# A change to a kernel

A Trainium2 kernel in raw Bass. Each change is traced through the code before it is run; then its result is given, and at the end why.

## The inputs

From the reference program:

~~~python
D_MODEL = 2048
BATCH = 1
SEQ = 256
DEPTH = 2
N_EVEN = (DEPTH + 1) // 2
N_ODD = DEPTH // 2
N_MEM = 256
ROPE_THETA = 500000.0
ROT_FRAC = 4
EPS = 1e-6
Q_BLOCK = 128
MLA_HEADS = 8
MLA_Q_RANK = 512
MLA_KV_RANK = 256
MLA_NOPE = 128
MLA_ROPE = 64
MLA_V = 128
MOBA_HEADS = 8
MOBA_DH = 128
MOBA_BLOCK = 256
MOBA_TOPK = 3
MOBA_QCHUNK = 32
SWA_HEADS = 16
SWA_KV_HEADS = 2
SWA_DH = 64
SWA_WINDOW = 128
DIL_HEADS = 6
DIL_DH = 128
DIL_PATTERNS = ((128, 1), (512, 4), (2048, 16))
MEM_HEADS = 4
MEM_DH = 128
MEMQ_W = MEM_HEADS * MEM_DH
EVEN_VW = MLA_HEADS * MLA_V + MOBA_HEADS * MOBA_DH + MEMQ_W
EVEN_SPLITS = (MLA_Q_RANK, MLA_KV_RANK, MLA_ROPE, 3 * MOBA_HEADS * MOBA_DH, MEMQ_W, EVEN_VW)
EVEN_IN = sum(EVEN_SPLITS)
ODD_VW = SWA_HEADS * SWA_DH + DIL_HEADS * DIL_DH + MEMQ_W
ODD_SPLITS = ((SWA_HEADS + 2 * SWA_KV_HEADS) * SWA_DH, 3 * DIL_HEADS * DIL_DH, MEMQ_W, ODD_VW)
ODD_IN = sum(ODD_SPLITS)
GRID_W = 64
CTX_LEN = 256
N_MIXERS = 2
N_LRU = (DEPTH + 1) // 2
def setup_inputs(seed=0):
    out = dict(first_inputs(seed))
    for name, value in second_inputs(seed + 1).items():
        if name != "x":
            out[name + "_2"] = value
    return out
def setup_inputs(seed=0):
    import zlib
    import numpy as np
    out = dict(_drawn_inputs(seed))
    spreads = {}
    factors = {'ev_norm_g': 8.0,
     'ev_q_norm_g': 8.0,
     'ev_kv_norm_g': 8.0,
     'ev_mem_norm_g': 8.0,
     'od_norm_g': 8.0,
     'od_sinks': 33.362,
     'od_mem_norm_g': 8.0,
     'final_norm_g': 2.807,
     'lru_conv_b_2': 3.117,
     'lru_gate_b_2': 25.695,
     'att_q_norm_2': 8.0,
     'att_k_norm_2': 8.0,
     'att_lambda_2': 6.981,
     'att_subln_2': 4.822}
    for name, (base, spread) in spreads.items():
        noise = np.random.default_rng([zlib.crc32(name.encode()), seed]).standard_normal(out[name].shape)
        drawn = base * np.exp(spread * noise) if base else spread * noise
        out[name] = __import__('jax').numpy.asarray(drawn.astype(out[name].dtype))
    for name, factor in factors.items():
        out[name] = (out[name] * factor).astype(out[name].dtype)
    return out
~~~

## The kernel

This version passes the check below. Parts that the changes do not touch are left out, as marked.

~~~python
import math
from contextlib import ExitStack
import numpy as np
import concourse.bass as bass
from concourse import mybir
F32 = mybir.dt.float32
F32R = mybir.dt.float32r
ACT = mybir.ActivationFunctionType
ALU = mybir.AluOpType
AX = mybir.AxisListType.X
P = 128
SEQ = 256
# ... lines 13 to 17 left out
MLA_HEADS, MLA_QR, MLA_KVR, NOPE, ROPE, MLA_DV = 8, 512, 256, 128, 64, 128
# ... lines 19 to 22 left out
EV_CKV = MLA_QR
EV_KPE = EV_CKV + MLA_KVR
EV_LAT = EV_KPE + ROPE
# ... lines 26 to 40 left out
OD_IN = OD_GATE + OD_VW
EV_QA = EV_QKV
EV_KVA = EV_QA + MLA_HEADS * (NOPE + ROPE)
ATT_HEADS, ATT_DH = 16, 64
GROUPS = 4
LRU_C = 8.0
LAM_INIT = 0.8 - 0.6 * math.exp(-0.3 * 1)
CHUNK = 512
SLOTS = 8
HIS = 4
UNIT = 2 * CHUNK
# ... lines 52 to 102 left out
for _t, _tile in enumerate(VECTORS):
# ... lines 104 to 114 left out
    def s_at(self, tt, kt=0):
# ... lines 116 to 160 left out
def lay_turns(first, plan, units):
    turns, at = [], 0
    for j, (heads, i, counts, pairs) in enumerate(plan):
# ... lines 164 to 227 left out
POS = {unit: at for at, unit in enumerate(RING)}
# ... lines 229 to 233 left out
SPLIT_BEFORE = []
_made = [0, 0]
for _name, _u in RING:
    SPLIT_BEFORE.append(sum(_made))
    if _name in ("mod", "gate_mod", "host_mod"):
        LO_BY.append(None)
        continue
    _pool = _name == "lru_in" and _u < 8 or shared_lo(_name, _u)
    LO_BY.append((_pool, _made[_pool]))
    _made[_pool] += 1
SPLIT_UNITS = [U for U, by in enumerate(LO_BY) if by is not None]
AHEAD = 5
MEM_PIECES = ((0, 256), (256, 512), (512, 1024), (1024, 1536), (1536, 2048))
MEM_BEFORE = {0: 0, 1: 1, 2: 2, 4: 3, 6: 4}
# ... lines 248 to 253 stand in the diff
    n = ATT_SPLIT * ((i if isinstance(i, int) else 0) + 1) + u
    return POS["att_in", n] if n < ATT_SPLIT * GROUPS else POS["att_out", n - ATT_SPLIT * GROUPS]
def used_by(U):
    return 2 if U + 1 < len(RING) and RING[U + 1][0] in ("gate_mod", "host_mod") else 1
def split_behind(U):
    return min(SPLIT_BEFORE[U + 1] + HIS, SPLIT_BEFORE[U + AHEAD + 1])
CHUNK_UNITS = {"uq": 2, "ukv": 1, "ev_out": 10, "od_out": 9}
def units_of(stage):
    return CHUNK_UNITS.get(stage, 8)
def multiplied(stage, c):
    return max(POS[stage, u] for u in range(c * units_of(stage), (c + 1) * units_of(stage))) + 1
def unit_width(stage, u):
    if stage == "ev_a" and u >= 8:
        return 2 * (EV_LAT - EV_CKV)
    return 2 * (OD_IN % CHUNK) if stage == "od_c" else UNIT
# ... lines 269 to 272 left out
for _g, _chunk in enumerate(EVICTED):
# ... lines 274 to 313 left out
YT = [("ev", p, 4 + j % 4) for j, p in enumerate((8, 9))] + [("ev", p, 2 + p % 2) for p in (4, 5, 6, 7)] + [("ev", p, 6 + p % 2) for p in range(4)] \
    + [("od", p, (0, 4, 5, 2, 4, 5, 2, 4, 5)[p]) for p in range(9)]
YT_AT = {(layer, p): j for j, (layer, p, _) in enumerate(YT)}
# ... lines 317 to 322 left out
def build(nc, t, consts, out):
    ctx = ExitStack()
    with ctx:
        def sb(name, shape, dtype=F32, owner=ctx):
            return owner.enter_context(nc.sbuf_tensor(name, shape, dtype))
        def sem(name):
            return ctx.enter_context(nc.semaphore(name))
        GROWS = nc.dram_tensor("gate_rows", [3, D], F32).ap()
        PS = ctx.enter_context(nc.psum_tensor("ps", [P, 8, CHUNK], F32))
        X = sb("x_res", [P, TT, D])
        CST = sb("consts", [P, NCONST_ALL])
        GT = sb("vectors_t", [P, VEC_COL[-1]])
        CS = sb("cond_t", [P, 2 * KT + 32])
        SEL = sb("row_sums", [P, 1])
        MODT = sb("mod_t", [P, 2, 48, 2])
        BC = sb("bcast", [P, 272])
        ST = sb("stats", [P, 9, 4])
        HS = sb("head_stats", [P, 2, 16])
# ... lines 341 to 347 stand in the diff
            with ExitStack() as start:
                MEMB = sb("mem_rows", [P, TT * D], owner=start)
                M1H = sb("mem_hi", [P, KT * SEQ], F32R, owner=start)
                M1L = sb("mem_lo", [P, KT * SEQ], F32R, owner=start)
                GRB = sb("vector_rows", [P, 4 * P], owner=start)
            HB = sb("proj", [P, 12800], owner=first)
            ATH = sb("act_hi", [P, 22 * SEQ], F32R, owner=first)
            ATL = sb("act_lo", [P, 22 * SEQ], F32R, owner=first)
            AR = sb("arena", [P, 5120], owner=first)
            CSTA = sb("consts_first", [P, NCONST - NCONST_ALL], owner=first)
# ... lines 358 to 373 stand in the diff
                return CST[:, at:at + width]
            return CSTA[:, at - NCONST_ALL:at - NCONST_ALL + width]
        def vec(name, k=0, n=1):
            return GT[:, VEC_AT[name] + k:VEC_AT[name] + k + n]
        def at(v, i=None, per=0):
            return v if i is None else i * per + v
        def carve(buf, first, parts):
            views = []
            for n in parts:
# ... lines 383 to 388 left out
        HE = HB[:, 0:TT * EV_W].rearrange("p (t c) -> p t c", c=EV_W)
        HO = HB[:, 0:TT * OD_IN].rearrange("p (t c) -> p t c", c=OD_IN)
        MEMX = MEMB[:].rearrange("p (t d) -> p t d", t=TT)
        GR = GRB[:].rearrange("p (v c) -> p v c", c=P)
        HQ = AR[:, 0:TT * EV_LAT].rearrange("p (t c) -> p t c", c=EV_LAT)
# ... lines 394 to 402 left out
        S = a_s.rearrange("p (a c) -> p a c", a=2)
# ... lines 404 to 407 left out
        XN, CN, CX = (BUF[:, j * TT * D:(j + 1) * TT * D].rearrange("p (t d) -> p t d", t=TT) for j in range(3))
        FG = BUF[:, 12288:12288 + D]
        TMP_B = BUF[:, 14336:16384].rearrange("p (j c) -> p j c", j=4)
        YL = BUF[:, 0:KT * 2 * SEQ].rearrange("p (k s) -> p k s", s=2 * SEQ)
        l_xc, l_gw, l_ri, SG, l_hs, LAF, LWF = carve(BUF, 8192, (1024, 1024, 2048, 512, 1024, 1024, 1024))
# ... lines 413 to 424 left out
        SQX, SQL, SQC, SQG = (SC[:, j:j + 8].rearrange("p (t c) -> p t c", t=TT) for j in (72, 56, 64, 80))
        XG, JUNK_C = XN, BUF[:, 16384:16384 + CHUNK]
        MSC = SC[:, 440:504]
        G_LAT, G_CTX, G_ATT = BUF[:, 12288:14336], BUF[:, 14336:16384], BUF[:, 0:D]
        TMP_G = G_LAT.rearrange("p (j c) -> p j c", j=4)
        XCH, XCL = GX[:, 0:CHUNK], GX[:, CHUNK:2 * CHUNK]
        GWH = GX[:, 2 * CHUNK:3 * CHUNK].rearrange("p (j d) -> p j d", j=4)
        d_qk, d_v, d_g, d_y, d_qkt, d_e, d_pt, d_os = carve(BUF, 0, (3072, 2048, 1024, 4096, 3072, 2048, 1024, 1024))
        RQK = d_qk.rearrange("p (t c) -> p t c", t=6)
# ... lines 434 to 440 stand in the diff
        HACC = (BUF[:, 0:2 * CHUNK].rearrange("p (w c) -> p w c", w=2), BUF[:, 6144:6144 + 2 * CHUNK].rearrange("p (w c) -> p w c", w=2))
        GACC = d_y[:, 3 * 1024:3 * 1024 + CHUNK]
        DSQ = BUF[:, 13312:16384]
        DT1, DT2 = d_qkt[:, 0:512], d_qkt[:, 512:1024]
        DS48, DS8 = SC[:, 0:48], SC[:, 48:56]
        DYH, DYL = FTH[:, :, 0:SEQ], FTL[:, :, 0:SEQ]
        s_mem = [sem(f"mem_landed{q}") for q in range(len(MEM_PIECES))]
        s_warm = sem("warm_operand_zeroed")
        s_first_rows, s_second_rows = sem("first_vector_rows_loaded"), sem("second_vector_rows_loaded")
        s_const, s_consta, s_rows, s_x, s_bc, s_ctx, s_fg, s_cx2, s_out = map(sem, (
            "const_loaded", "first_const_loaded", "vector_rows_loaded", "x_loaded", "bcast_loaded",
            "ctx_loaded", "final_g_loaded", "ctx_loaded_again", "out_stored"))
        s_w = [sem(f"weights_landed{j}") for j in range(SLOTS)]
        s_hi, s_lo, s_lop, s_wused = map(sem, ("weights_hi", "weights_lo_by_vector", "weights_lo_by_gpsimd", "weight_units_used"))
        s_vt, s_vec, s_cond, s_cs, s_cz = map(sem, ("vectors_transposed", "vectors_ready", "cond_hi", "cond_ready", "cond_spaced"))
        s_sq, s_sqc, s_ms, s_rt, s_rs = map(sem, ("squares_summed", "chunk_squares_summed", "mean_square", "root_taken", "rstd_ready"))
        s_xn, s_xt, s_tmp, s_xh, s_xl = map(sem, ("rows_normalized", "rows_transposed", "features_scaled", "features_hi", "features_lo"))
        s_gd, s_ge, s_rh, s_re = map(sem, ("chunk_first_tile_done", "chunk_evicted", "residual_gated", "residual_added"))
        s_rope, s_kpe, s_kpt = map(sem, ("rope_done", "kpe_transposed", "kpe_ready"))
        s_kd, s_kdt, s_kts, s_t1, s_qk, s_sc, s_sm, s_mx, s_ex, s_pt, s_pe, s_o, s_rl, s_ys, s_yt, s_yh, s_ye = map(sem, (
# ... lines 461 to 463 left out
        s_sk, s_sk2, s_l2 = map(sem, ("sink_shifted", "sink_max", "sink_added"))
        s_mods, s_modt, s_modd, s_msc = map(sem, ("mod_rows_ready", "mod_summed", "mod_ready", "mod_scale_ready"))
        s_gm, s_gsum = map(sem, ("gate_mod_step", "gate_summed"))
        s_hm, s_hs, s_hcol = map(sem, ("hosted_mod_step", "hosted_mod_summed", "hosted_mod_ready"))
        s_dve = sem("vector_step")
        s_lam, s_exl, s_ltab, s_xg, s_xn0, s_xn1 = map(sem, (
            "lru_decay_ready", "lru_exp_ready", "lru_table_ready", "x_times_final_g", "rows0_chunk_normalized", "rows1_chunk_normalized"))
        SQUARED = np.cumsum([2, 2, 4, 2, 2]).tolist()
        s_gw = [sem(f"gate_weights_landed{b}") for b in range(2)]
        s_ri = sem("last_gates_taken")
        s_gxh, s_gxl = map(sem, ("gate_operands_hi", "gate_operands_lo"))
        s_cv, s_xc, s_gt, s_sg, s_gs, s_ab, s_w2a, s_w2, s_sqr, s_ix, s_b, s_sn, s_hsum, s_y, s_bv = map(sem, (
            "lru_conv_tap", "lru_conv", "lru_gates", "lru_sigmoids", "lru_silu", "lru_a", "lru_a2", "lru_1ma2", "lru_sqrt",
            "lru_ix", "lru_b", "lru_scan", "lru_sum", "lru_y", "lru_block_vectors"))
        s_yhi, s_ylo = map(sem, ("y_hi", "y_lo"))
        s_gst, s_gbr, s_gcol = map(sem, ("gate_columns_stored", "gate_rows_loaded", "gate_columns_ready"))
        s_dqe, s_dstep, s_tstep, s_pstep, s_dm, s_dp0, s_qn = map(sem, (
            "diff_chunk_evicted", "diff_head_step", "diff_tail_step", "diff_prep_step", "diff_qk_ms", "diff_qk_root", "diff_qk_normal"))
        s_e1, s_e2, s_e3, s_e4, s_e5, s_e8, s_e9, s_e10, s_e11, s_oe = map(sem, (
            "diff_qk_transposed", "diff_qk_ready", "diff_scores", "diff_max", "diff_exp", "diff_weights",
# ... lines 484 to 489 stand in the diff
        OUT_UNITS = ([(c, u) for c in range(2) for u in range(OUT_AHEAD)] + [(c, u) for c in range(2) for u in range(OUT_AHEAD, 8)]
                     + [(c, u) for c in range(2, 4) for u in range(8)])
        OUT_DONE = [max(j for j, unit in enumerate(OUT_UNITS) if unit[0] == c) + 1 for c in range(4)]
        OUT_FILL = ((0, 1), (2,), (3,), (4,), (5,), (6,), (7,), (8, 9))
        block = ctx.enter_context(nc.Block())
        def landed(U, i=None, per=0):
            return at(16 * (U // SLOTS + 1), i, 16 * per // SLOTS)
        def lo_made(U, i=None, per=0, turns=0):
            pool, before = LO_BY[U]
            per = ATT_SPLIT if per == ATT_RING else per
            return s_lop if pool else s_lo, at(before + 1 - turns * per, i, per)
        def raw_free(U, i=None, per=0, turns=0):
            return s_wused, at(U + 1 - turns * per, i, per)
        @block.sync
        def _(sp):
            sp.dma_start(ident, consts[:, 0:P]).then_inc(s_const, 16)
            def unit(U, w, k0, nk, col, n, i=None, per=0):
                dst = raw(U, nk * n).rearrange("p (k n) -> p k n", k=nk)
                cols = col if i is None else sp.snap(col)
                if U + per >= SLOTS:
                    back = U + per - SLOTS
# ... lines 511 to 513 left out
                src = w.rearrange("(k p) n -> p k n", p=P)[:, k0:k0 + nk, bass.ds(cols, n)]
                sp.dma_start(dst, src).then_inc(s_w[U % SLOTS], 16)
# ... lines 516 to 529 left out
            for U, (stage, u) in enumerate(RING[:FIRST_LOOPED]):
                if U in MEM_BEFORE:
                    n = MEM_BEFORE[U]
                    cols = slice(*MEM_PIECES[n])
                    sp.dma_start(MEMX[:, :, cols], mem[:, :, cols]).then_inc(s_mem[n], 16)
                weights(U, stage, u)
                if U == 7:
                    for v, tile in enumerate(VECTORS[1:], 1):
# ... lines 538 to 551 left out
                if U in (10, 12):
                    half = slice((U - 10) * CHUNK, (U - 8) * CHUNK)
                    sp.dma_start(X[:, :, half], t["x"].rearrange("b (t p) d -> p (b t) d", p=P)[:, :, half]).then_inc(s_x, 16)
# ... lines 555 to 559 left out
            def lru_units(i):
                loop = i is not None
                for b in range(2):
                    n = sp.snap(i * 2 + b) if loop else b
                    for part in range(2):
                        for half in range(2):
                            U = UNIT0["lru_in"] + b * 4 + part * 2 + half
                            unit(U, lw, half * 8, 8, i * 256 + (part * D + b * P) if loop else part * D + b * P, P, i, 8 if loop else 0)
# ... lines 568 to 597 left out
            with sp.Fori(1, GROUPS) as i:
                att_units(i)
            for j, (c, u) in enumerate(OUT_UNITS[:16]):
                if j == 6:
                    sp.wait_ge(s_modd, N_ROUND)
                    sp.wait_ge(s_gcol, GROUPS - 1)
# ... lines 604 to 609 left out
            for c in range(4):
                cols = slice(c * CHUNK, (c + 1) * CHUNK)
                if c < 3:
                    sp.wait_ge(s_re, RES0["att_out"] + c + 1)
                    sp.dma_start(ov[:, :, cols], X[:, :, cols]).then_inc(s_out, 16)
                else:
                    for tt in range(TT):
                        sp.wait_ge(s_re, RES0["att_out"] + 4 + tt)
                        sp.dma_start(ov[:, tt, cols], X[:, tt, cols]).then_inc(s_out, 16)
            sp.wait_ge(s_out, 80)
        @block.tensor
        def _(pe):
            def split_ready(U, i=None, per=0):
                pe.wait_ge(*lo_made(U, i, per))
            def multiply(U, k0, nk, kt, n, tiles, x, i=None, per=0, hold=None, order=None, tile_done=None):
# ... lines 625 to 630 left out
                for m, bank in tiles:
                    if hold is not None and m in hold:
                        pe.wait_ge(*hold[m])
                    for k in range(k0, k0 + nk):
                        xh, xl = x(k, m)
                        for j, (a, w) in enumerate(((xh, wh), (xh, wl), (xl, wh))):
# ... lines 637 to 644 left out
            def xt(k, m):
                cols = slice(k * SEQ + m * P, k * SEQ + (m + 1) * P)
                return ATH[:, cols], ATL[:, cols]
# ... lines 648 to 681 left out
            def features_ready(ahead=0):
                pe.wait_ge(s_xl, fills[0] - ahead)
            MB = 3
            def fill_mod(u):
# ... lines 686 to 691 left out
                pe.wait_ge(s_w[U % SLOTS], landed(U))
# ... lines 693 to 817 left out
            def mem1(k, m):
                cols = slice(k * SEQ + m * P, k * SEQ + (m + 1) * P)
                return M1H[:, cols], M1L[:, cols]
# ... lines 821 to 825 left out
            for u in range(8):
# ... lines 827 to 833 left out
                if u == 4:
                    pe.wait_ge(s_rows, S_ROWS)
                    for v, rows in enumerate(VEC_ROWS[1:], 1):
# ... lines 837 to 941 left out
            def lru_first(part, half, lat):
                U = UNIT0["lru_in"] + part * 2 + half
                split_ready(U)
                if not lat:
                    pe.wait_ge(s_xl, FEATURES_CTX + (4 if half else 8))
# ... lines 947 to 950 left out
                tokens = slice(lat * SEQ, (lat + 1) * SEQ)
                for k in range(8):
                    kk = half * 8 + k
                    if lat:
                        pe.wait_ge(s_xl, FEATURES_CTX + 8 + kk // 2 + 1)
                    for j, (W, x) in enumerate(((high(U), FTH), (high(U), FTL), (low(U), FTH))):
# ... lines 957 to 976 left out
            def lru_gates(b, i=None):
# ... lines 978 to 980 left out
                for j in range(4):
                    for k, (W, x) in enumerate(((GWH, XCH), (GWH, XCL), (GWL, XCH))):
                        mm = pe.matmul(PS[:, 4 + j, :], W[:, j, :], x, start=(k == 0), stop=(k == 2))
                mm.then_inc(s_gt, 1)
            def lru_products(b, i=None):
                n = lambda plus: at(b + plus, i, 2)
                pe.wait_ge(s_xc, n(1))
                for part in range(2):
                    if part:
                        pe.wait_ge(s_gs, n(1))
                    for half in range(2):
                        U = UNIT0["lru_in"] + b * 4 + part * 2 + half
# ... lines 993 to 996 left out
                        for k in range(8):
                            w = slice(k * P, (k + 1) * P)
                            kk = half * 8 + k
                            for j, (W, x) in enumerate(((high(U), FTH), (high(U), FTL), (low(U), FTH))):
# ... lines 1001 to 1045 left out
                multiply(POS["lru_out", 32 + u], 2 * u, 2, KT, CHUNK, [(0, 0), (1, 1)], ft, hold={1: (s_hcol, 2)} if u == 0 else None)
                for j in LAT_BEHIND.get(u, ()):
                    to_features(tiles_of(XN), j, 1, lat_normal)
            def wait(s, value):
                if not isinstance(value, int) or value > 0:
                    pe.wait_ge(s, value)
            def att_unit(i, u):
                part, v = divmod(u, 8)
                hold = None
                first = isinstance(i, int) and i < 0
# ... lines 1056 to 1062 stand in the diff
                        hold = {0: (s_re, RES0["att_out"]) if first else (s_dqe, i * 4 + 4), 2: (s_dqe, i * 4 + 5)}
                elif part == 2:
                    tiles = [(m, 4 + m) for m in range(4)]
                    if v == 0 and not first:
                        hold = {0: (s_e5, i * 8 + 8), 2: (s_e10, i * 8 + 8), 3: (s_oe, i * 8 + 8)}
                else:
                    tiles = [(2, 0), (3, 1)]
                    if v == 0:
                        pe.wait_ge(s_dqe, i * 4 + 6)
                if isinstance(i, int):
                    multiply(att_at(i, u), 2 * v, 2, KT, CHUNK, tiles, ft, hold=hold)
                else:
                    multiply(att_at(i, u), 2 * v, 2, KT, CHUNK, tiles, ft, i, ATT_RING, hold)
            def qk_transposes(i, j):
                if j == 0:
# ... lines 1078 to 1084 stand in the diff
                    mm = pe.transpose(PS[:, 3, tt * P:(tt + 1) * P], RQK[:, 4 + tt, j * P:(j + 1) * P], ident)
                mm.then_inc(s_e1, 1)
            def scores(i, s, ahead=0):
                j, tt = divmod(s, 2)
                if s == 0:
                    pe.wait_ge(s_dqe, i * 4 + (4 * ahead + 3))
# ... lines 1091 to 1100 stand in the diff
                if s >= 1:
                    pe.wait_ge(s_e10, i * 8 + s)
                for kt in range(4):
                    mm = pe.transpose(PS[:, 6, kt * P:(kt + 1) * P], DE[:, s % 2, 0, kt * P:(kt + 1) * P], ident)
                mm.then_inc(s_e9, 1)
            def weights_values(i, s):
                pe.wait_ge(s_e10, i * 8 + (s + 1))
                if s >= 1:
                    pe.wait_ge(s_oe, i * 8 + s)
# ... lines 1110 to 1164 left out
            with pe.Fori(0, GROUPS - 2) as i:
                heads_behind(i)
            heads_behind(GROUPS - 2)
# ... lines 1168 to 1171 left out
                if c == 0:
                    pe.wait_ge(s_ylo, KT + 2 * u + 2)
                multiply(UNIT0["att_out"] + j, 2 * u, 2, KT, CHUNK, [(m, 2 * ((c + 1) % 2) + m) for m in range(TT)], att_y,
                         tile_done=s_gd if j == len(OUT_UNITS) - 1 else None)
            last = GROUPS - 1
            for s in range(8):
                if s < 7:
                    scores(last, s + 1)
                if s:
# ... lines 1181 to 1187 stand in the diff
                    if n == 0:
                        weights_transposes(last, s)
            weights_values(last, 7)
            for j in range(OUT_FILL[7][-1] + 1, 2 * OUT_AHEAD - 1):
                out_unit(j)
            pe.wait_ge(s_oe, 8 * GROUPS)
            for q in range(2):
                pe.wait_ge(s_oy, GROUPS + q)
                for j in range(2 * q, 2 * q + 2):
# ... lines 1197 to 1206 left out
        def _(act):
# ... lines 1208 to 1211 left out
            def hi(U, n=UNIT, i=None, per=0):
                act.wait_ge(s_w[U % SLOTS], landed(U, i, per))
                if SPLIT_BEFORE[U] >= HIS:
                    act.wait_ge(s_wused, at(SPLIT_UNITS[SPLIT_BEFORE[U] - HIS] + 1, i, per))
                act.copy(high(U, n), raw(U, n)).then_inc(s_hi, 1)
            def his(stage, units, n=UNIT, i=None, per=0):
# ... lines 1218 to 1229 left out
            def squares(r, rows, junk):
                for j, row in enumerate(rows):
# ... lines 1232 to 1254 left out
            def evict(stage, c):
                act.wait_ge(s_gd, EVICTED.index((stage, c)) + 1)
                r, j0, n, silu = {"mkv0": 0, "mkv1": 0, "ev_a": 1, "ev_b": 1, "uq": 2, "ukv": 2, "od_b": 3, "od_c": 3}[stage], 0, CHUNK, False
                cols = slice(c * CHUNK, (c + 1) * CHUNK)
                if stage in ("mkv0", "mkv1"):
                    rows = MKV[:, 0 if stage == "mkv0" else 1]
                elif stage == "ev_a":
                    rows, cols, n = HQ, slice(EV_CKV, EV_LAT) if c else slice(0, MLA_QR), EV_LAT - EV_CKV if c else MLA_QR
                elif stage == "ev_b":
                    rows, silu = HE, c >= EV_GATE // CHUNK
                elif stage == "uq":
                    rows, cols = HE, slice(EV_QA + c * CHUNK, EV_QA + (c + 1) * CHUNK)
                elif stage == "ukv":
                    rows, j0, cols = HE, 2, slice(EV_KVA + c * CHUNK, EV_KVA + (c + 1) * CHUNK)
                elif stage == "od_b":
                    rows, silu = HO, c >= OD_GATE // CHUNK
                else:
                    rows, silu, n, cols = HO, True, OD_IN % CHUNK, slice(OD_IN // CHUNK * CHUNK, OD_IN)
                if stage in ("uq", "od_b"):
                    act.wait_ge(s_rs, r + 1)
                for m in range(TT):
                    if m:
                        act.wait_ge(s_wused, multiplied(stage, c))
                    act.activation(rows[:, m, cols], PS[:, BANKS[stage, c][m], 0:n], ACT.Silu if silu else ACT.Copy,
# ... lines 1279 to 1285 left out
            def y_hi_of(layer, p):
                j = YT_AT[layer, p]
                act.wait_ge(s_yt, j + 1)
                act.copy(ATH[:, 2 * p * SEQ:(2 * p + 2) * SEQ], PS[:, YT[j][2], :]).then_inc(s_yh, 1)
            def head_turn(turn):
                h, n0 = turn.heads, 2 * turn.number
                for a in range(1 if h.pair else 2):
                    act.wait_ge(s_t1, n0 + a + (2 if h.pair else 1))
                    w = SEQ if h.pair else 2 * SEQ
                    ins = act.copy(QKT[:, a, 0:w], PS[:, 4 + a, 0:w])
                    if h is MLA:
                        ins = act.copy(QRT[0:ROPE, a, 0:SEQ], PS[0:ROPE, 6 + a, 0:SEQ])
# ... lines 1298 to 1374 left out
            for j, (first, end) in enumerate(((0, MLA_QR), (0, MLA_QR), (EV_CKV, EV_KPE), (EV_CKV, EV_KPE))):
# ... lines 1376 to 1412 left out
            act.copy(a_kt, PS[:, 5, :]).then_inc(s_kts, 1)
# ... lines 1414 to 1422 left out
            O = SPLIT_BEFORE[UNIT0["od_out"]]
            hi_to(O + 13)
            act.wait_ge(s_ctx, 16)
            squares(4, token_tiles(CX), BUF[:, 14336:16384])
# ... lines 1427 to 1457 left out
            def rows1_normalized(c):
                cols = slice(c * CHUNK, (c + 1) * CHUNK)
                act.activation(XN[:, 1, cols], XG[:, 1, cols], ACT.Copy, scale=ST[:, 5, 3:4]).then_inc(s_xn1, 1)
# ... lines 1461 to 1469 left out
            def y_hi(first, count, dest, src):
                for k in range(first, first + count):
                    act.copy(dest[:, k, :], src[:, k, :]).then_inc(s_yhi, 1)
            def gate_hi(m, b, loaded):
                act.wait_ge(s_gw[b], loaded)
                act.copy(GWH, GW[:, b, :, :]).then_inc(s_gxh, 1)
                act.wait_ge(s_xc, m(3))
                act.copy(XCH, XC[:, b, :, :].rearrange("p c s -> p (c s)")).then_inc(s_gxh, 1)
            def lru_block(b, ahead, i=None):
# ... lines 1479 to 1491 left out
                for u in range(early):
                    hi(ahead + u, UNIT, i, 8)
                act.wait_ge(s_w2, n(1))
                act.activation(LWF, LWF, ACT.Sqrt, scale=-1.0).then_inc(s_sqr, 1)
                for u in range(early, 4 if i is not None else 3):
                    if u == 2:
                        gate_hi(lambda plus: n(plus + 1), (b + 1) % 2, 64 * (KT // 2) if i is None else i * 64 + 64 * (1 + b))
                    hi(ahead + u, UNIT, i, 8)
# ... lines 1500 to 1538 left out
            def lru_squares(c):
                act.wait_ge(s_re, RES0["lru_out"] + c + 1)
                chunk_squares(X, SQL, c, BUF[:, 7680:8192])
                chunk_squares(CX, SQC, c, BUF[:, 7680:8192])
# ... lines 1543 to 1549 left out
            chunk_squares(X, SQL, 3, BUF[:, 7680:8192])
# ... lines 1551 to 1563 left out
            chunk_squares(CX, SQC, 3, BUF[:, 7680:8192])
            his("att_in", [4])
            root(8, 2)
            def att_hi(i, units):
                for u in units:
                    hi(att_at(i, u), UNIT, None if isinstance(i, int) else i, ATT_RING)
            def take_chunk(i, part, dest, tiles, bank, silu=False):
# ... lines 1571 to 1574 left out
                for m in range(tiles):
                    ins = act.activation(dest[:, m, :], PS[:, bank + m, :], ACT.Silu) if silu else act.copy(dest[:, m, :], PS[:, bank + m, :])
                ins.then_inc(s_dqe, 1)
            def exponentials(i, s, ahead=0):
                act.wait_ge(s_e4, i * 8 + (8 * ahead + s + 1))
# ... lines 1580 to 1583 left out
            def weights_out(i, s):
                act.wait_ge(s_e9, i * 8 + (s + 1))
                act.copy(DPT[:, s % 2, :], PS[:, 6, :]).then_inc(s_e10, 1)
            def outputs_root(i):
                act.wait_ge(s_om, i + 1)
                act.activation(DS8, DS8, ACT.Sqrt).then_inc(s_or, 1)
            def outputs_out(i, bank):
                act.wait_ge(s_dyt, i + 1)
                for j in range(2):
                    y = DYT[:, 4 * i + 2 * j:4 * i + 2 * j + 2, :] if isinstance(i, int) else DYT[:, bass.ds(i * 4 + 2 * j, 2), :]
                    ins = act.copy(y, PS[:, bank + j, :].rearrange("p (k s) -> p k s", k=2))
# ... lines 1595 to 1602 stand in the diff
                if heads:
                    outputs_root(i)
                att_hi(i, [21, 22, 23])
                act.wait_ge(s_dm, i + 2)
                act.activation(DS48, DS48, ACT.Sqrt).then_inc(s_dp0, 1)
                att_hi(i, range(24, 28))
                if heads:
                    outputs_out(i, 2)
                take_chunk(i, 2, RV, 4, 4)
# ... lines 1612 to 1615 left out
                if tail:
                    act.wait_ge(s_dye, GROUPS - 1)
# ... lines 1618 to 1648 left out
            with act.Fori(0, GROUPS - 2) as i:
                heads_behind(i)
            heads_behind(GROUPS - 2, True)
            last = GROUPS - 1
            def output_squares(s):
                act.wait_ge(s_oe, last * 8 + s + 1)
                g = s % 2 * 4 + s // 2
                act.activation(BUF[:, D:D + P], OS[:, s % 2, s // 2 * P:(s // 2 + 1) * P], ACT.Square, accum_out=DS8[:, g:g + 1]).then_inc(s_osq, 1)
            for s in range(8):
                if s:
                    his("att_out", [j + 4 for j in OUT_FILL[s - 1]])
                if s < 7:
                    exponentials(last, s + 1)
                if s == 1:
                    take_chunk(last, 3, RG, 2, 0, silu=True)
                weights_out(last, s)
# ... lines 1665 to 1671 stand in the diff
            output_squares(7)
            act.wait_ge(s_osq, 8)
            outputs_root(last)
            his("att_out", range(OUT_FILL[7][1] + 4, 2 * OUT_AHEAD + 3))
            for q in range(2):
                k = 2 * OUT_AHEAD + 2 * q
                act.wait_ge(s_dyt, GROUPS + q)
                act.copy(DYH[:, k:k + 2, :], PS[:, 6 + q, :].rearrange("p (k s) -> p k s", k=2)).then_inc(s_yhi, 2)
            his("att_out", [2 * OUT_AHEAD + 3])
# ... lines 1681 to 1683 left out
        def _(dve):
# ... lines 1685 to 1689 left out
            def lo(U, n=UNIT, i=None, per=0):
                dve.wait_ge(s_hi, at(SPLIT_BEFORE[U] + 1, i, ATT_SPLIT if per == ATT_RING else per))
                dve.tensor_tensor(out=low(U, n), in0=raw(U, n), in1=high(U, n).bitcast(F32),
                                  op=ALU.subtract).then_inc(s_lo, 1)
            def los(stage, units, n=UNIT, i=None, per=0):
# ... lines 1695 to 1719 left out
            def split_features(dest_hi, dest_lo, tmp, first=0, count=8, off=0):
                for j in range(first, first + count):
# ... lines 1722 to 1729 left out
                    dve.tensor_tensor(out=dest_lo(j + off), in0=src, in1=h.bitcast(F32), op=ALU.subtract).then_inc(s_xl, 1)
            def rope(name, x, table, rot, lead):
                tab = const(table).rearrange("p (t z c) -> p t z c", t=TT, z=2)
                half = rot // 2
# ... lines 1734 to 1743 left out
                for tt in range(TT):
                    v = x(tt)
                    dve.tensor_tensor(out=ra, in0=v, in1=wide(0, tt, 0, rot), op=ALU.mult)
                    dve.tensor_tensor(out=part(rb, 0, half), in0=part(v, half, rot), in1=wide(1, tt, 0, half), op=ALU.mult)
                    link(dve.tensor_tensor(out=part(rb, half, rot), in0=part(v, 0, half), in1=wide(1, tt, half, rot), op=ALU.mult))
# ... lines 1749 to 1761 left out
            def mod_columns(r, bank=3):
# ... lines 1763 to 1766 left out
                cols = MODT[:, layer, 4 * c:4 * c + 4 * n, :]
                parts = PS[:, bank, :].rearrange("p (b g q) -> p b g q", b=4, g=4)
                for w in range(2):
                    ins = dve.tensor_reduce(cols[:, :, w].rearrange("p (s b) -> p s b", b=4),
                                            parts[:, :, :, w:2 * n:2].rearrange("p b g s -> p s b g"), AX, ALU.add)
                link(ins)
                dve.tensor_tensor(out=cols, in0=cols, in1=GT[:, first:first + 4 * n].unsqueeze(2).to_broadcast([P, 4 * n, 2]),
                                  op=ALU.add).then_inc(s_modd, 1)
            def ropes_behind(stage, u):
                heads = lambda H, first, end, c: (lambda tt: H[:, tt, first:end].rearrange("p (h c) -> p h c", c=c))
                if (stage, u) in (("ev_b", 8 * 4 + 1), ("ev_b", 8 * 5 + 1)):
                    half = u // 8 - 4
                    dve.wait_ge(s_ge, evicted("ev_b", 2 + half))
                    rope(f"moba{half}", lambda tt: HE[:, tt, 0:2048].rearrange("p (z h c) -> p z h c", z=2, c=DH)[:, :, 4 * half:4 * half + 4, 0:32],
# ... lines 1781 to 1807 left out
            def y_lo_of(layer, p):
                j = YT_AT[layer, p]
                cols = slice(2 * p * SEQ, (2 * p + 2) * SEQ)
                dve.wait_ge(s_yh, j + 1)
                dve.tensor_tensor(out=ATL[:, cols], in0=PS[:, YT[j][2], :], in1=ATH[:, cols].bitcast(F32), op=ALU.subtract).then_inc(s_ye, 1)
            def head_turn(turn):
# ... lines 1814 to 1816 left out
                for a in range(2):
# ... lines 1818 to 1831 left out
                    if h.pair:
# ... lines 1833 to 1838 left out
                        ins = dve.tensor_tensor(out=SN[:, a, :], in0=NM[:, a, :], in1=nsink, op=ALU.subtract)
# ... lines 1840 to 1892 left out
            for v, rows in enumerate(VEC_ROWS[1:], 1):
# ... lines 1894 to 1919 left out
            link(dve.tensor_tensor(out=SC[:, 66:67], in0=SC[:, 65:66], in1=SC[:, 64:65], op=ALU.subtract))
# ... lines 1921 to 2007 left out
            def normalized(dest, rows, r, cols=slice(0, D)):
                dve.wait_ge(s_rs, r + 1)
                for tt in range(TT):
                    ins = dve.tensor_scalar(dest[:, tt, cols], rows[:, tt, cols], ST[:, r, tt:tt + 1], None, ALU.mult)
                ins.then_inc(s_xn, 1)
            O = SPLIT_BEFORE[UNIT0["od_out"]]
# ... lines 2014 to 2024 left out
            for u in range(27, 36):
                lo_to(min(O + u + HIS, O + 36))
# ... lines 2027 to 2029 left out
            last = slice(3 * CHUNK, 4 * CHUNK)
# ... lines 2031 to 2049 left out
            def rows0_normalized(c):
                cols = slice(c * CHUNK, (c + 1) * CHUNK)
                dve.tensor_scalar(XN[:, 0, cols], XG[:, 0, cols], ST[:, 5, 2:3], None, ALU.mult).then_inc(s_xn0, 1)
# ... lines 2053 to 2060 left out
            def conv(n, b):
# ... lines 2062 to 2067 left out
                for step, (j, first, end) in enumerate(((0, 2, SEQ), (1, 1, SEQ), (3, 0, SEQ - 1))):
# ... lines 2069 to 2072 left out
            def gate_lo(n, b):
                dve.wait_ge(s_gxh, n(0) * 2 + 1)
                dve.tensor_tensor(out=GWL[:], in0=GW[:, b, :, :], in1=GWH.bitcast(F32), op=ALU.subtract)
                dve.wait_ge(s_gxh, n(0) * 2 + 2)
                dve.tensor_tensor(out=XCL, in0=XC[:, b, :, :].rearrange("p c s -> p (c s)"), in1=XCH.bitcast(F32),
                                  op=ALU.subtract).then_inc(s_gxl, 1)
# ... lines 2079 to 2101 left out
            def y_lo(first, count, dest_hi, dest_lo, src, base):
                for k in range(first, first + count):
                    dve.wait_ge(s_yhi, base + k + 1)
                    dve.tensor_tensor(out=dest_lo[:, k, :], in0=src[:, k, :], in1=dest_hi[:, k, :].bitcast(F32),
                                      op=ALU.subtract).then_inc(s_ylo, 1)
# ... lines 2107 to 2115 left out
            with dve.Fori(0, KT // 2 - 1) as i:
                for b in range(2):
                    decays(block_n(b, i), b)
                    conv(block_n(b + 1, i), 1 - b)
                    lo(UNIT0["lru_in"] + 8 + 4 * b, UNIT, i, 8)
                    gate_lo(block_n(b + 1, i), 1 - b)
                    recur(block_n(b, i))
                    for u in range(1, 4):
                        lo(UNIT0["lru_in"] + 8 + 4 * b + u, UNIT, i, 8)
# ... lines 2125 to 2142 left out
            def hosted(n):
                c, j = divmod(n, 8)
                U = POS["host_mod", n]
                dve.wait_ge(s_w[U % SLOTS], landed(U))
# ... lines 2147 to 2167 left out
            def gated_residual(stage, c, used, tiles, gates, bank, rows, scratch, again=0):
                cols = slice(c * CHUNK, (c + 1) * CHUNK)
# ... lines 2170 to 2173 left out
                for m in range(len(tiles)):
                    ins = dve.tensor_tensor(out=scratch[:, m * CHUNK:(m + 1) * CHUNK], in0=PS[:, bank + m, :], in1=gates[m][:, cols], op=ALU.mult)
                ins.then_inc(s_rh, 1)
                dve.wait_ge(s_rh, q + 1 - RES0["lru_out"])
                for m in range(len(tiles)):
                    x = tiles[m][:, cols]
                    ins = dve.tensor_tensor(out=x, in0=scratch[:, m * CHUNK:(m + 1) * CHUNK], in1=x, op=ALU.add)
                ins.then_inc(s_re, 1)
            def lru_residual(c, first=0, count=4, again=0):
                tiles = [CX[:, 0, :], CX[:, 1, :], X[:, 0, :], X[:, 1, :]][first:first + count]
                gated_residual("lru_out", c, multiplied("lru_out", c + again), tiles, [G_CTX, G_CTX, G_LAT, G_LAT][first:first + count],
                               4 * ((c + 1) % 2) + first, 32, BUF[:, 4096:6144], again)
# ... lines 2186 to 2201 left out
            normalized(XN, X, 7, slice(0, D // 2))
            normalized(XN, X, 7, slice(D // 2, D))
# ... lines 2204 to 2224 left out
            def att_lo(i, units):
                for u in units:
                    U = att_at(i, u)
                    if not LO_BY[U][0]:
                        lo(U, UNIT, None if isinstance(i, int) else i, ATT_RING)
            def gate_mod(i, g):
                fixed = isinstance(i, int)
                U = POS["gate_mod", 8 * (i if fixed else 0) + g]
                if fixed:
                    dve.wait_ge(s_w[U % SLOTS], landed(U))
                else:
                    dve.wait_ge(s_w[U % SLOTS], landed(U, i, ATT_RING))
# ... lines 2237 to 2240 left out
                    else:
                        dve.wait_ge(s_gm, i * 16 + k)
                        ins = dve.scalar_tensor_tensor(out=acc, in0=rows, scalar=by, in1=acc, op0=ALU.mult, op1=ALU.add)
                    ins.then_inc(s_gm, 1)
            def gate_columns(i):
                first = VEC_AT["mod_b_2"] + 48 + 2 * KT
                if isinstance(i, int):
                    dest, bias = MODT[:, 1, 2 * KT + 4 * i:2 * KT + 4 * i + 4, 0], GT[:, first + 4 * i:first + 4 * i + 4]
                else:
# ... lines 2250 to 2255 stand in the diff
            def combine(i, s, link):
                a = s % 2
                dve.wait_ge(s_e5, i * 8 + (s + 1))
                link(dve.reciprocal(RL[:, a, :], LS[:, a, :]))
                link(dve.tensor_tensor(out=RL[:, a, 1:2], in0=RL[:, a, 1:2], in1=NLAM, op=ALU.mult))
                link(dve.tensor_scalar(DE[:, a, 1, :], DE[:, a, 1, :], RL[:, a, 1:2], None, ALU.mult))
                dve.scalar_tensor_tensor(out=DE[:, a, 0, :], in0=DE[:, a, 0, :], scalar=RL[:, a, 0:1], in1=DE[:, a, 1, :],
                                         op0=ALU.mult, op1=ALU.add).then_inc(s_e8, 1)
            def output(i, s):
# ... lines 2265 to 2307 left out
            def projections_behind(i, heads, tail=False):
# ... lines 2309 to 2326 left out
                att_lo(i, [26])
                qk_rotate(4, link)
                att_lo(i, [27])
                qk_rotate(5, link)
                assert done[0] == PER_PREP
                for u in range(28, 32):
                    att_lo(i, [u])
                    if tail:
                        y_lo(2 * (u - 28), 2, DYH, DYL, DYT, KT)
# ... lines 2336 to 2346 stand in the diff
                    split_features(part(FTH, 0), part(FTL, 0), TMP_B, j, 1)
                att_lo(-1, [5 + u])
            att_lo(-1, range(15, 20))
            projections_behind(-1, False)
            def heads_behind(i, tail=False):
                link, done = linker(s_dstep, i, PER_HEADS)
                for s in range(8):
                    combine(i, s, link)
                    if s == 0:
                        att_lo(i, [3])
# ... lines 2357 to 2363 left out
            with dve.Fori(0, GROUPS - 2) as i:
                heads_behind(i)
            heads_behind(GROUPS - 2, True)
            last = GROUPS - 1
# ... lines 2368 to 2371 left out
            for s in range(8):
                if s < 7:
                    maxima(last, s + 1)
                if s:
                    los("att_out", [j + 4 for j in OUT_FILL[s - 1]])
                    output(last, s - 1)
                if s < 7:
                    combine(last, s + 1, link)
                if s == 3:
                    dve.wait_ge(s_dqe, 4 * GROUPS)
                    tail_link(dve.tensor_tensor(out=RG[:].rearrange("p t (j c) -> p (t j) c", c=P), in0=RG[:].rearrange("p t (j c) -> p (t j) c", c=P),
                                                in1=SUBG.unsqueeze(1).to_broadcast([P, 8, P]), op=ALU.mult))
                    dve.wait_ge(s_e2, 4 * GROUPS)
            los("att_out", [OUT_FILL[7][0] + 4])
            output(last, 7)
            dve.wait_ge(s_osq, 8)
            dve.tensor_scalar(DS8, DS8, 1.0 / P, EPS, ALU.mult, ALU.add).then_inc(s_om, 1)
            dve.wait_ge(s_or, GROUPS)
            tail_link(dve.reciprocal(DS8, DS8))
            dve.wait_ge(s_oe, 8 * GROUPS)
            for q in range(2):
                for j in range(2 * q, 2 * q + 2):
                    for tt in range(TT):
                        o, g = OS[:, tt, j * P:(j + 1) * P], tt * 4 + j
                        ins = dve.scalar_tensor_tensor(out=o, in0=o, scalar=DS8[:, g:g + 1], in1=RG[:, tt, j * P:(j + 1) * P],
# ... lines 2397 to 2399 left out
            for q in range(2):
                k = 2 * OUT_AHEAD + 2 * q
                dve.wait_ge(s_yhi, KT + k + 2)
                dve.tensor_tensor(out=DYL[:, k:k + 2, :], in0=PS[:, 6 + q, :].rearrange("p (k s) -> p k s", k=2),
                                  in1=DYH[:, k:k + 2, :].bitcast(F32), op=ALU.subtract).then_inc(s_ylo, 2)
            los("att_out", [2 * OUT_AHEAD + 3])
            def att_residual(c):
                gated_residual("att_out", c, UNIT0["att_out"] + OUT_DONE[c], [X[:, 0, :], X[:, 1, :]], [G_ATT, G_ATT], 2 * ((c + 1) % 2), 48,
                               BUF[:, 13312:14336])
            def last_residual(tt):
                if tt == 0:
                    dve.wait_ge(s_gd, len(EVICTED) + 1)
                gated_residual("att_out", 3, UNIT0["att_out"] + OUT_DONE[3] - (1 - tt), [X[:, tt, :]], [G_ATT], tt, 48,
                               BUF[:, 13312 + tt * CHUNK:13824 + tt * CHUNK], tt)
# ... lines 2414 to 2423 left out
        def _(pool):
            def weights_lo(U, i=None):
                pool.wait_ge(s_hi, at(SPLIT_BEFORE[U] + 1, i, 8))
                pool.tensor_tensor(out=low(U), in0=raw(U), in1=high(U).bitcast(F32),
                                   op=ALU.subtract).then_inc(s_lop, 1)
# ... lines 2429 to 2442 left out
            for c in range(3):
                cols = slice(c * CHUNK, (c + 1) * CHUNK)
                pool.wait_ge(s_re, RES0["od_out"] + c + 1)
                for tt in range(TT):
                    ins = pool.tensor_tensor(out=XG[:, tt, cols], in0=X[:, tt, cols], in1=FG[:, cols], op=ALU.mult)
# ... lines 2448 to 2485 left out
~~~

## The check

Each version is built for the chip and then run in the instruction-level simulator with its race detector on. The run must end, and the outputs must be finite and agree with the reference within bounds. A version can fail by a data race, a semaphore race, a deadlock, NaN or inf, wrong values, a read of memory that it has not written, or a refusal by the build. The simulator fills memory that was never written with NaN and refuses most reads of bytes that still belong to an earlier tile. The race detector takes semaphore waits and drains, with what follows from them, as order. Queue order serves between TensorE's matmuls and transposes, except in the row-tile case below; on another engine it does not order a compute instruction's write after an earlier compute instruction's read, whatever the distance. It also counts as data races, when nothing orders them, two engines on one PSUM bank and 32-partition quadrant, reads included; two matmuls from different row tiles of one tiling mode into one bank and quadrant; and two Pool instructions in which different Q7 cores both read or both write the same 16 partitions, the cores being counted from each operand's start partition. A wait on an engine's compute instruction covers its earlier compute instructions. Most reads of SBUF or PSUM bytes last written under another tensor's name are refused, padding included.

## Change 1, to the kernel above

~~~diff
--- before.py
+++ after.py
@@ -248,6 +248,7 @@
 def mem_piece(j):
     return next(n for n, (first, end) in enumerate(MEM_PIECES) if first <= 2 * P * j < end)
 GATES_AT = 15872
+SCORES_AT = 10240
 ATT_RING, ATT_SPLIT = 40, 32
 GATE_TAKEN = 1
 def att_at(i, u):
@@ -341,7 +342,7 @@
         SC = sb("scalars", [P, 512])
         with ExitStack() as as_landed:
             RA = sb("ring", [P, SLOTS, UNIT], owner=as_landed)
-        WL = sb("ring_lo", [P, SLOTS, UNIT], F32R)
+        WL = sb("ring_lo", [P, HIS, UNIT], F32R)
         WH = sb("ring_hi", [P, HIS, UNIT], F32R)
         with ExitStack() as first:
             MKVB = sb("mem_kv", [P, 2 * TT * 2 * MEMW], owner=first)
@@ -358,16 +359,20 @@
         with ExitStack() as as_gates:
             sb("second_block_head", [P, GATES_AT], owner=as_gates)
             GX = sb("gate_split", [P, 3 * CHUNK], F32R, owner=as_gates)
+        with ExitStack() as as_scores:
+            sb("second_block_rows", [P, SCORES_AT], owner=as_scores)
+            DQKH = sb("diff_qk_hi", [P, 4, CHUNK + SEQ], F32R, owner=as_scores)
         BUF = sb("second_block", [P, 17536])
         FTH = sb("features_hi", [P, KT, 2 * SEQ], F32R)
         FTL = sb("features_lo", [P, KT, 2 * SEQ], F32R)
         GWL = sb("gate_weights_lo", [P, 4, P], F32R)
+        DQKL = sb("diff_qk_lo", [P, 4, CHUNK + SEQ], F32R)
         def raw(U, n=UNIT):
             return RA[:, U % SLOTS, 0:n]
         def high(U, n=UNIT):
             return WH[:, SPLIT_BEFORE[U] % HIS, 0:n]
         def low(U, n=UNIT):
-            return WL[:, U % SLOTS, 0:n]
+            return WL[:, SPLIT_BEFORE[U] % HIS, 0:n]
         def const(name):
             at, width = CONSTS[name]
             if at < NCONST_ALL:
@@ -434,7 +439,6 @@
         RV = d_v.rearrange("p (t c) -> p t c", t=4)
         RG = d_g.rearrange("p (t c) -> p t c", t=2)
         DYT = d_y.rearrange("p (k s) -> p k s", s=SEQ)
-        DQK = d_qkt.rearrange("p (h c) -> p h c", h=4)
         DE = d_e.rearrange("p (a c s) -> p a c s", a=2, c=2)
         DPT = d_pt.rearrange("p (a c) -> p a c", a=2)
         OS = d_os.rearrange("p (t c) -> p t c", t=TT)
@@ -484,6 +488,7 @@
             "diff_w_transposed", "diff_w_ready", "diff_o", "diff_o_ready"))
         s_om, s_or, s_oy, s_dyt, s_dye = map(sem, ("diff_o_ms", "diff_o_root", "diff_y", "diff_y_transposed", "diff_y_ready"))
         s_osq = sem("diff_o_square")
+        s_qkl = sem("diff_qk_low_ready")
         N_CONST_BC = 5
         S_ROWS = 16 * sum(len(tile) for tile in VECTORS[1:])
         OUT_AHEAD = 6
@@ -1056,7 +1061,7 @@
                 if part == 0:
                     tiles = [(2, 2), (3, 3)]
                     if v == 0:
-                        wait(s_e2, i * 4 + 4)
+                        wait(s_qkl, i * 4 + 4)
                 elif part == 1:
                     tiles = [(m, m) for m in range(4)]
                     if v == 0:
@@ -1078,7 +1083,7 @@
                     pe.wait_ge(s_qn, i + 2)
                     wait(s_dye, i + 1)
                 else:
-                    pe.wait_ge(s_e2, i * 4 + (4 + j))
+                    pe.wait_ge(s_qkl, i * 4 + (4 + j))
                 for kt in range(4):
                     pe.transpose(PS[:, 2, kt * P:(kt + 1) * P], RQK[:, kt, j * P:(j + 1) * P], ident)
                 for tt in range(TT):
@@ -1091,10 +1096,11 @@
                 else:
                     pe.wait_ge(s_e5, i * 8 + s)
                 if tt == 0:
-                    pe.wait_ge(s_e2, i * 4 + (4 * ahead + j + 1))
-                for c in range(2):
-                    mm = pe.matmul(PS[:, 4 + c, :], DQK[64 * c:64 * c + 64, j, CHUNK + tt * P:CHUNK + (tt + 1) * P],
-                                   DQK[64 * c:64 * c + 64, j, 0:CHUNK], start=True, stop=True)
+                    pe.wait_ge(s_qkl, i * 4 + (4 * ahead + j + 1))
+                for n, (q, k) in enumerate(((DQKH, DQKH), (DQKL, DQKH), (DQKH, DQKL))):
+                    for c in range(2):
+                        mm = pe.matmul(PS[:, 4 + c, :], q[64 * c:64 * c + 64, j, CHUNK + tt * P:CHUNK + (tt + 1) * P],
+                                       k[64 * c:64 * c + 64, j, 0:CHUNK], start=n == 0, stop=n == 2)
                 mm.then_inc(s_e3, 1)
             def weights_transposes(i, s):
                 pe.wait_ge(s_e8, i * 8 + (s + 1))
@@ -1181,7 +1187,7 @@
                     weights_values(last, s - 1)
                 for n, j in enumerate(OUT_FILL[s]):
                     if j == 0:
-                        pe.wait_ge(s_e2, 4 * GROUPS)
+                        pe.wait_ge(s_qkl, 4 * GROUPS)
                     if j == OUT_AHEAD:
                         pe.wait_ge(s_dqe, 4 * GROUPS)
                     out_unit(j)
@@ -1595,8 +1601,8 @@
                 ins.then_inc(s_dye, 1)
             def qk_out(i, j):
                 act.wait_ge(s_e1, i * 4 + (j + 5))
-                act.copy(DQK[:, j, 0:CHUNK], PS[:, 2, :])
-                act.copy(DQK[:, j, CHUNK:CHUNK + SEQ], PS[:, 3, 0:SEQ]).then_inc(s_e2, 1)
+                act.copy(DQKH[:, j, 0:CHUNK], PS[:, 2, :]).then_inc(s_e2, 1)
+                act.copy(DQKH[:, j, CHUNK:CHUNK + SEQ], PS[:, 3, 0:SEQ]).then_inc(s_e2, 1)
             def projections_behind(i, heads, tail=False):
                 take_chunk(i, 1, RQK[:, 0:4, :], 4, 0)
                 att_hi(i, [20])
@@ -1665,7 +1671,7 @@
                 if s:
                     output_squares(s - 1)
             act.activation(SC[:, 438:439], ident[:, 0:1], ACT.Sqrt)
-            act.wait_ge(s_e2, 4 * GROUPS)
+            act.wait_ge(s_e2, 8 * GROUPS)
             act.wait_ge(s_gst, 48)
             act.dma_start(G_ATT, GROWS[2].unsqueeze(0).to_broadcast([P, D])).then_inc(s_gbr, 16)
             his("att_out", [OUT_FILL[7][0] + 4])
@@ -2250,6 +2256,12 @@
                     dest, bias = MODT[:, 1, bass.ds(i * 4 + 2 * KT, 4), 0], GT[:, bass.ds(i * 4 + first, 4)]
                 dve.wait_ge(s_gsum, i + 1)
                 dve.tensor_tensor(out=dest, in0=PS[:, 7, 2 * P:2 * P + 4], in1=bias, op=ALU.add).then_inc(s_gcol, 1)
+            def qk_lo(i, j):
+                dve.wait_ge(s_e2, i * 8 + (2 * j + 9))
+                dve.tensor_tensor(out=DQKL[:, j, 0:CHUNK], in0=PS[:, 2, :], in1=DQKH[:, j, 0:CHUNK].bitcast(F32), op=ALU.subtract)
+                dve.wait_ge(s_e2, i * 8 + (2 * j + 10))
+                dve.tensor_tensor(out=DQKL[:, j, CHUNK:CHUNK + SEQ], in0=PS[:, 3, 0:SEQ],
+                                  in1=DQKH[:, j, CHUNK:CHUNK + SEQ].bitcast(F32), op=ALU.subtract).then_inc(s_qkl, 1)
             def maxima(i, s, ahead=0):
                 dve.wait_ge(s_e3, i * 8 + (8 * ahead + s + 1))
                 dve.tensor_reduce(NM[:, s % 2, :], PS[:, 4:6, :], AX, ALU.max, negate=True).then_inc(s_e4, 1)
@@ -2336,11 +2348,15 @@
                 for j in range(3):
                     if j == 2:
                         maxima(i, 0, 1)
+                        qk_lo(i, 2)
                     att_lo(i, [32 + j])
+                    if j < 2:
+                        qk_lo(i, j)
                     if j == 2 and heads:
                         gate_columns(i)
                     if tail and j < 2:
                         y_lo(8 + 2 * j, 2, DYH, DYL, DYT, KT)
+                qk_lo(i, 3)
             att_lo(-1, range(5, 10))
             for u, behind in ROWS_IN_KEYS.items():
                 for j in behind:
~~~

### Trace

1. Hunks in the diff's order.
 - `SCORES_AT = 10240` is new.
 - `WL` shrinks from `SLOTS` (8) to `HIS` (4) slots of `UNIT` = 1024 fp32.
 - `as_scores` pads 10240 columns, then declares `DQKH` [P,4,768] F32R. `DQKL` of the same shape is added after `GWL`. `low(U)` is now indexed by `SPLIT_BEFORE[U] % HIS`.
 - The `DQK` view is removed and `s_qkl` is added.
 - PE waits on `s_e2` become waits on `s_qkl` in `att_unit`, `qk_transposes`, `scores` and the tail. `scores` becomes three products into banks 4 and 5.
 - `qk_out` writes `DQKH` and increments `s_e2` twice. The ACT tail waits for 8·GROUPS.
 - `qk_lo` (DVE) reads banks 2 and 3 and `DQKH`, and writes `DQKL`. `projections_behind` calls it for j = 0..3.

2. `s_e2` counts. Each `qk_out` now gives 2, so a group gives 8 and four groups give 32. `qk_lo(i, j)` waits for `i * 8 + (2 * j + 9)` and then `+10`. At i = -1 that is 1,2 / 3,4 / 5,6 / 7,8; at i = 0 it runs 9..16; at i = 2, j = 3 the last value is 32. ACT's tail wait is 32. DVE keeps `dve.wait_ge(s_e2, 4 * GROUPS)` = 16, now only half the total, but DVE has already waited for 32 in `qk_lo(2, 3)`. The stale number loses nothing.

3. `s_qkl` counts. One per j, 4 per group. `qk_transposes(i, j)` waits for `i * 4 + (4 + j)`: at i = -1, j = 1 this is 1, met by `qk_lo(-1, 0)`. So PE rewrites banks 2 and 3 only after DVE has read them. Within `qk_lo`, DVE reads bank 2 after the first copy, while ACT may read bank 3: different banks. The second subtract waits for the second copy.

4. Can DVE and PE block each other? DVE's order is `qk_lo` 0, `qk_lo` 1, `maxima(i, 0, 1)`, `qk_lo` 2, `qk_lo` 3. `maxima` needs `scores(i, 0, 1)`, which needs `s_qkl` at `i*4+5`, given by `qk_lo` 0. PE must issue it before the fourth transposes, which wait for `qk_lo` 2. The PE order there is left out, so this stays open.

5. Operands of the new instructions. `qk_lo` takes one PSUM input and one SBUF input; the PSUM skill page allows VectorE one tensor input from PSUM. `scores` sends row tile 0 to bank 4 and row tile 64 to bank 5, so different row tiles never share a bank. Each bank has one start (n = 0) and one stop (n = 2). The products are hi·hi, lo·hi and hi·lo, the usual split.

6. Where does `DQKH` lie? The carve gives 3072 + 2048 + 1024 + 4096 = 10240, then `d_qkt` of 3072, up to 13312. `DQKH` is 4·768 = 3072 columns at 10240, the same bytes as the former `DQK`. The overlay works because `as_scores` closes before `BUF` is declared: the allocation returns to the same base, as with `GX` at 15872. `DQKH` is written and read under its own name; `DT1` and `DT2` are written into and read from these bytes as `BUF`. `DQKL` has its own space, and DVE writes it before `s_qkl`.

7. Slot reuse in `low`. `lo(U)` waits for `s_hi` at `SPLIT_BEFORE[U] + 1`. `hi(U)` waits for `s_wused` past the split unit `HIS` back, which held the same `WL` slot. Loop strides of 8 and 32 splits are multiples of 4. Taken alone, the rotation is ordered.

8. Where does `WL` lie? The lines are:
 `with ExitStack() as as_landed:` / `RA = sb("ring", [P, SLOTS, UNIT], owner=as_landed)` / `WL = sb("ring_lo", [P, HIS, UNIT], F32R)` / `WH = sb("ring_hi", [P, HIS, UNIT], F32R)`.
 `as_landed` closes before `WL` is declared, so `RA` is released and the next allocation starts at its base, by the same mechanism as step 6. In the passing kernel `WL` had 8·1024 columns, exactly `RA`'s bytes. `low(U)` and `raw(U)` both used `U % SLOTS`, so the subtraction ran in place.

9. New addresses, in bytes per partition from `RA`'s base. `RA` covers 0..32768, eight slots of 4096. `WL` covers 0..16384, `RA` slots 0-3. `WH` now starts at 16384 and ends at 32768, `RA` slots 4-7. Before, `WH` started at 32768, outside `RA`. So `high` slot n is now `raw` slot n + 4. Step 7 covered `WL` against itself only; its conclusion does not extend to `RA`.

10. First trips. SP's `unit` waits only when `U + per >= SLOTS`, so units 0..7 are issued with no wait for ring reuse, and unit 4 lands in `RA[:, 4, :]`, bytes 16384..20480. ACT's first `hi` has `SPLIT_BEFORE` = 0: it waits for its own `s_w[U % SLOTS]` at 16, and not for `s_wused`, since 0 < `HIS`. It then writes `WH[:, 0]`, the same bytes 16384..20480. If that unit is U = 0, it waits for `s_w[0]`; unit 4 signals `s_w[4]`. Does issue order help? The DMA skill page states that completion is not FIFO per issuing engine and that only the full 16 means a DMA's data has landed. Nothing orders the DMA write of unit 4 against the ACT write.

11. The next splits repeat it: `high` slots 1, 2 and 3 fall on raw slots 5, 6 and 7, being filled by units 5, 6 and 7. Either arrival order is damaging. If unit 4 lands later, it destroys the high part that PE still has to read. If it landed earlier, `hi` destroys the raw weights, and the later `hi` of unit 4 reads bytes last written as `ring_hi`. The exact composition of `RING` is left out, but the mkv stage and the split counters place split units at the start.

12. `WL` is affected too: `low` slot n lies on raw slot n. For unit 4, `low` goes to raw slot 0, where SP may refill unit 8 once unit 0 is used. The DMA into slot 0 is not ordered against the write of `low(4)` or its PE reads, because SP's reuse guard concerns unit 0 only.

13. Weighing. The score split itself traces cleanly, apart from the unseen PE order in step 4, reached much later. The ring overlay is met in the very first weight units, on every schedule. The first conflict is a write against a write, a DMA into raw slot 4 and ACT's first high copy, with no semaphore between. A refused read under the wrong name (G) follows it and is the runner-up. The forecast is a data race in SBUF.

Verdict before the run: it fails with a data race (chance of passing: 4 in 100).

### Result

The version failed with a data race.

~~~text
RaceCondition: Single-core race (core 0)
WRITE(ring_hi) without proper synchronization with prior op WRITE(ring) that updates weights_landed4 to 16, but this WRITE only waited on weights_landed4 >= 0. The prior op is SDMA packets on HWDGE queue of SP (qSPDynamicHW) engines 0,1,2,3,4,5,6,7,8,9,10,11,12,13,14,15 (#9 on engine 0).
Prior Instruction I-61 :  SP DMACopy out=[dt.float32@ring_set+4096:[[8192, 128], [512, 2], [1, 512]]] in=[dt.float32@in_ev_w_mem_kv_set+1048576:[[1024, 128], [131072, 2], [1, 512]]] queue=qSPDynamicHW mode=Copy oob_is_err=True cce_op=AluOpType.bypass single_packet=False ant_dge_precooked=True  update:S[weights_landed4]+=16
Current Instruction I-12615 : ACT TensorCopy wait:S[weights_landed0]>=16 out=[dt.float32r@ring_hi_set:[[4096, 128], [1, 1024]]] in=[dt.float32@ring_set:[[8192, 128], [1, 1024]]]  update:S[weights_hi]++1
~~~

## Trying a fix

Step 10 found it: I-12615 waits `weights_landed0` >= 16, while I-61 fills byte 4096 of `ring` under `weights_landed4`. `WH` must clear `RA`, so `WL` and `low` return to `SLOTS`; the low parts, lacking space, move into dead bytes of `BUF` and `GWL`.

~~~diff
--- before.py
+++ after.py
@@ -343,5 +343,5 @@
         with ExitStack() as as_landed:
             RA = sb("ring", [P, SLOTS, UNIT], owner=as_landed)
-        WL = sb("ring_lo", [P, HIS, UNIT], F32R)
+        WL = sb("ring_lo", [P, SLOTS, UNIT], F32R)
         WH = sb("ring_hi", [P, HIS, UNIT], F32R)
         with ExitStack() as first:
@@ -361,5 +361,7 @@
             GX = sb("gate_split", [P, 3 * CHUNK], F32R, owner=as_gates)
         with ExitStack() as as_scores:
-            sb("second_block_rows", [P, SCORES_AT], owner=as_scores)
+            DKL = sb("diff_k_lo", [P, 4, CHUNK], F32R, owner=as_scores)
+            sb("second_block_rows", [P, SCORES_AT - 4 * CHUNK - 4 * P], owner=as_scores)
+            DQLB = sb("diff_q_lo", [P, 4, P], F32R, owner=as_scores)
             DQKH = sb("diff_qk_hi", [P, 4, CHUNK + SEQ], F32R, owner=as_scores)
         BUF = sb("second_block", [P, 17536])
@@ -367,5 +369,5 @@
         FTL = sb("features_lo", [P, KT, 2 * SEQ], F32R)
         GWL = sb("gate_weights_lo", [P, 4, P], F32R)
-        DQKL = sb("diff_qk_lo", [P, 4, CHUNK + SEQ], F32R)
+        DQL = (GWL, DQLB)
         def raw(U, n=UNIT):
             return RA[:, U % SLOTS, 0:n]
@@ -373,5 +375,5 @@
             return WH[:, SPLIT_BEFORE[U] % HIS, 0:n]
         def low(U, n=UNIT):
-            return WL[:, SPLIT_BEFORE[U] % HIS, 0:n]
+            return WL[:, U % SLOTS, 0:n]
         def const(name):
             at, width = CONSTS[name]
@@ -1098,8 +1100,11 @@
                 if tt == 0:
                     pe.wait_ge(s_qkl, i * 4 + (4 * ahead + j + 1))
-                for n, (q, k) in enumerate(((DQKH, DQKH), (DQKL, DQKH), (DQKH, DQKL))):
-                    for c in range(2):
-                        mm = pe.matmul(PS[:, 4 + c, :], q[64 * c:64 * c + 64, j, CHUNK + tt * P:CHUNK + (tt + 1) * P],
-                                       k[64 * c:64 * c + 64, j, 0:CHUNK], start=n == 0, stop=n == 2)
+                for c in range(2):
+                    rows = slice(64 * c, 64 * c + 64)
+                    qh, kh = DQKH[rows, j, CHUNK + tt * P:CHUNK + (tt + 1) * P], DQKH[rows, j, 0:CHUNK]
+                    pe.matmul(PS[:, 4 + c, :], qh, kh, start=True, stop=False)
+                    pe.matmul(PS[:, 4 + c, :], DQL[j // 2][rows, 2 * (j % 2) + tt, :], kh, start=False, stop=False)
+                    mm = pe.matmul(PS[:, 4 + c, :].rearrange("p (t s) -> p t s", t=4), qh, DKL[rows, :, j * P:(j + 1) * P],
+                                   start=False, stop=True)
                 mm.then_inc(s_e3, 1)
             def weights_transposes(i, s):
@@ -2259,8 +2264,10 @@
             def qk_lo(i, j):
                 dve.wait_ge(s_e2, i * 8 + (2 * j + 9))
-                dve.tensor_tensor(out=DQKL[:, j, 0:CHUNK], in0=PS[:, 2, :], in1=DQKH[:, j, 0:CHUNK].bitcast(F32), op=ALU.subtract)
+                dve.tensor_tensor(out=DKL[:, :, j * P:(j + 1) * P], in0=PS[:, 2, :].rearrange("p (t s) -> p t s", t=4),
+                                  in1=DQKH[:, j, 0:CHUNK].rearrange("p (t s) -> p t s", t=4).bitcast(F32), op=ALU.subtract)
                 dve.wait_ge(s_e2, i * 8 + (2 * j + 10))
-                dve.tensor_tensor(out=DQKL[:, j, CHUNK:CHUNK + SEQ], in0=PS[:, 3, 0:SEQ],
-                                  in1=DQKH[:, j, CHUNK:CHUNK + SEQ].bitcast(F32), op=ALU.subtract).then_inc(s_qkl, 1)
+                dve.tensor_tensor(out=DQL[j // 2][:, 2 * (j % 2):2 * (j % 2) + 2, :], in0=PS[:, 3, 0:SEQ].rearrange("p (t s) -> p t s", t=2),
+                                  in1=DQKH[:, j, CHUNK:CHUNK + SEQ].rearrange("p (t s) -> p t s", t=2).bitcast(F32),
+                                  op=ALU.subtract).then_inc(s_qkl, 1)
             def maxima(i, s, ahead=0):
                 dve.wait_ge(s_e3, i * 8 + (8 * ahead + s + 1))
~~~

`WL` covers `RA` again and `WH` lies beyond it; space matches the passing kernel. Key lows replace `RQK` columns already transposed; the next key chunk likely follows the last scores. Query lows use `GWL` and columns 9728 to 10240, which no printed attention line touches. Risks are an unseen user of those bytes, the three-dimensional matmul operand and the unseen order of step 4. A pass is likelier than not. Chance of passing: 66 in 100.

The patched version passed the check.

The run confirms the ring layout and the rehoused low parts together; it was not made on a chip. The fault is cured and the three products stay; the smaller `WL` and the separate `DQKL` are given up. "fills byte 4096 of `ring`" is false: `ring_set+4096` counts fp32 elements, so byte 16384. Reuse of `RQK`, of `GWL` and of columns 9728 to 10240 rested partly on left-out lines. The stale `dve.wait_ge(s_e2, 4 * GROUPS)` remains and, as step 2 found, loses nothing; `8 * GROUPS` would only be clearer.

## Why change 1 failed

The deciding rule combines the allocation order in the code with what the Trainium skill's page "DMA: Bandwidth & Descriptors" states: only the full count shows that a DMA's data has landed, and ACT here had waited only for `weights_landed0`. Before the change, `WL` at exactly `RA`'s size kept `WH` beyond the ring, and `low(U)` shared its slot index with `raw(U)`. A chip would be harmed: a late DMA can destroy the high part before it is multiplied.

The trace in hindsight. The forecast was right. Steps 8 to 10 decided it and hold. The message bears out the guess "If that unit is U = 0".

Step 11 rested on the left-out `RING`, and step 12 also on the left-out reuse wait in `unit`. The conflict of step 12, `low(4)` on raw slot 0, was not reported by itself; the patched version removes it, because `low` again uses `U % SLOTS`. Step 4's doubt is settled for the patched version: it keeps the order of the `qk_lo` calls and the waits on `s_qkl`, and it ran to its end.

To carry over. When a buffer declared after a closed `ExitStack` changes size, compare its bytes with the released buffer's and place the next declarations again. A ring overlay that relies on equal slots also needs equal slot indices.
